# A change to a kernel

A Trainium2 kernel in Tile. Each change is traced through the code before it is run; then its result is given, and at the end why.

## The inputs

From the reference program:

~~~python
D_MODEL = 1024
BATCH = 1
SEQ = 1024
DEPTH = 1
DEC_BATCH = 8
DEC_SEQ = 4
PAST_LEN = 2048
PAGE_SIZE = 128
SSM_WIDTH = D_MODEL // 2
SSM_GROUP = 16
N_SSM_GROUPS = SSM_WIDTH // SSM_GROUP
SSM_STATE = 64
SSM_BLOCK = 128
HEAD_DIM = 64
ATTN_WIDTH = D_MODEL - SSM_WIDTH
N_HEADS = ATTN_WIDTH // HEAD_DIM
N_KV_HEADS = 2
GQA_GROUP = N_HEADS // N_KV_HEADS
Q_WIDTH = N_HEADS * HEAD_DIM
KV_WIDTH = N_KV_HEADS * HEAD_DIM
WINDOW = 128
ROPE_THETA = 500000.0
ROPE_DIM = HEAD_DIM // 4
N_MEM = 256
MEM_HEADS = 4
MEM_HEAD_DIM = D_MODEL // MEM_HEADS
D_FF = 2816
RMS_EPS = 1e-6
IN_WIDTH = SSM_WIDTH + Q_WIDTH + 2 * KV_WIDTH
NEG_INF = -1e30
kernel_name = "hymba_s5_swa_sink_macaron_memory_step"
_first_inputs = setup_inputs
_narrow_inputs = setup_inputs
~~~

The reference program's inputs, by name, type and shape:

~~~text
x_prompt: float32 [1, 1024, 1024]
x_sample: float32 [8, 4, 1024]
state_ssm_re: float32 [8, 32, 64]
state_ssm_im: float32 [8, 32, 64]
cache_swa_k: float32 [8, 128, 2, 64]
cache_swa_v: float32 [8, 128, 2, 64]
cache_mem_k: float32 [8, 256, 4, 256]
cache_mem_v: float32 [8, 256, 4, 256]
mem_prompt: float32 [1, 256, 1024]
ffn1_pre_g: float32 [1024]
ffn1_w_gate: float32 [1024, 2816]
ffn1_w_up: float32 [1024, 2816]
ffn1_w_down: float32 [2816, 1024]
ffn1_post_g: float32 [1024]
mix_pre_g: float32 [1024]
w_in: float32 [1024, 1280]
ssm_a_re: float32 [32, 64]
ssm_a_im: float32 [32, 64]
ssm_log_step: float32 [32]
ssm_b_re: float32 [32, 64, 16]
ssm_b_im: float32 [32, 64, 16]
ssm_c_re: float32 [32, 16, 64]
ssm_c_im: float32 [32, 16, 64]
ssm_d: float32 [512]
ssm_w_glu: float32 [512, 512]
ssm_b_glu: float32 [512]
attn_sinks: float32 [8]
ssm_out_g: float32 [512]
attn_out_g: float32 [512]
w_out: float32 [1024, 1024]
mix_post_g: float32 [1024]
mem_norm_g: float32 [1024]
w_mem_q: float32 [1024, 1024]
w_mem_k: float32 [1024, 1024]
w_mem_v: float32 [1024, 1024]
w_mem_o: float32 [1024, 1024]
xa_pre_g: float32 [1024]
xa_post_g: float32 [1024]
ffn2_pre_g: float32 [1024]
ffn2_w_gate: float32 [1024, 2816]
ffn2_w_up: float32 [1024, 2816]
ffn2_w_down: float32 [2816, 1024]
ffn2_post_g: float32 [1024]
~~~

## The kernel

This version passes the check below. Parts that the changes do not touch are left out, as marked.

~~~python
import math
import concourse.bass as bass
import concourse.tile as tile
from concourse import mybir
F32 = mybir.dt.float32
F32R = mybir.dt.float32r
I32 = mybir.dt.int32
AF = mybir.ActivationFunctionType
ALU = mybir.AluOpType
AX = mybir.AxisListType
PSUM = bass.MemoryType.PSUM
NT = 352
NP = 1024
NTOK = 1056
NH = 22
EPS = 1e-6
ORDER = (2, 0, 1)
P_ATT, P_SSM, P_U, P_GLU, P_MEM = 0, 10000, 20000, 25000, 30000
MAGIC = 12582912.0
PASSES = ((0, 0), (0, 1), (1, 0))
F_A = (0, 0, 1, 1)
G_FFN1_PRE, G_FFN1_POST, G_MIX_PRE, G_MIX_POST, G_XA_PRE, G_XA_POST, G_FFN2_PRE, G_FFN2_POST, G_MEM, G_CAT = range(10)
SP_W, SP_WS, SP_M, SP_C, SP_CS, SP_COS, SP_SIN, SP_N = 0, 64, 192, 320, 464, 592, 720, 848
def decoder_step(tc, a, o):
    nc = tc.nc
    v, sc, gp, pe, sy = nc.vector, nc.scalar, nc.gpsimd, nc.tensor, nc.sync
    def pool(name, side):
        return tc.alloc_tile_pool(name=name, bufs=1, side=side, reuse_waits="tile")
# ... lines 29 to 31 left out
    pbase = tc.alloc_tile_pool(name="pbase", bufs=1, space=PSUM)
    ps = [tc.alloc_tile_pool(name="psum", bufs=1, space=PSUM)]
# ... lines 34 to 36 left out
    def X(t, shape=(128, 8, NT), dtype=F32R):
        return xp[0].tile(list(shape), dtype, name=f"X{t}", tag=f"X{t}", bufs=2)
    def R(tag, shape, bufs=1, dtype=F32, p=None):
        return (p or rp[0]).tile(list(shape), dtype, name=tag, tag=tag, bufs=bufs)
    def K(i):
        return kp_.tile([128, 2816], F32, name=f"K{i}", tag=f"K{i}", bufs=1)
    def K8(i):
        return K(i).rearrange("p (k n) -> p k n", n=NT)
    def Q(n=NT):
        return sm.tile([128, NT], F32, name="q", tag="q", bufs=3)[:, :n]
    def S(n=NT):
        return sm.tile([128, NT], F32, name="sq", tag="sq", bufs=2)[:, :n]
    def tiny(w=8, tag="ti", bufs=12):
        return sm.tile([128, 8], F32, name=tag, tag=tag, bufs=bufs)[:, :w]
    turn = [ps[0]] * 6
    def bank():
        turn.append(turn.pop(0))
        return turn[-1].tile([128, 512], F32, name="mm", tag="mm", bufs=turn.count(turn[-1]))
    def pbank():
        return pbase.tile([128, 512], F32, name="px", tag="px", bufs=2)
    def wbank(tag, bufs=1):
        return ps[0].tile([128, 512], F32, name=tag, tag=tag, bufs=bufs)
    def at(base):
        tc.cur_priority = base
    def cload(p, name, shape):
        t = p.tile(shape, F32, name="c_" + name)
        sy.dma_start(t, a[name])
        return t
    def scratch(name, shape):
        return tc.dram_tile(shape, F32, name=name)
    def stage(src, raw=None, width=1024):
        if raw is None:
            raw = wp.tile([128, 1024], F32, name="raw", tag="raw", bufs=2)[:, :width]
        sy.dma_start(raw, src)
        return raw
    def loadw(src, raw=None, width=1024):
        if raw is None:
            raw = stage(src, width=width)
        w = wp.tile([128, 2, 1024], F32R, name="w", tag="w", bufs=6)[:, :, :width]
        sc.activation(w[:, 0], raw, AF.Copy)
        v.tensor_sub(w[:, 1], raw, w[:, 0].bitcast(F32))
        return w
    def mm3(p, w, col, x, k, first, last, n=NT):
        for i, (wa, xa) in enumerate(PASSES):
            pe.matmul(p, w[:, wa, col:col + 128], x[xa][:, k, :n],
                      start=first and i == 0, stop=last and i == 2)
    def total(n=NT):
        return sm.tile([128, NT], F32, name="tot", tag="tot", bufs=2)[:, :n]
    def addsq(tot, c, first, n=NT, eng=v):
        q = tot if first else S(n)
        sc.activation(q, c, AF.Square)
        if not first:
            eng.tensor_add(tot, tot, q)
    def sqsum(chunks, n=NT, eng=v):
        tot = total(n)
        for i, c in enumerate(chunks):
            addsq(tot, c, i == 0, n, eng)
        return tot
    def rsqrt(ms, y, t):
        v.tensor_scalar(y.bitcast(I32), ms.bitcast(I32), -0.5, float(0x5F1FFFF9), op0=ALU.mult, op1=ALU.add)
        v.scalar_tensor_tensor(t, y, -0.703952253, y, op0=ALU.mult, op1=ALU.mult)
        v.tensor_mul(t, t, ms)
        v.scalar_tensor_tensor(y, t, 0.703952253 * 2.38924456, y, op0=ALU.add, op1=ALU.mult)
        v.tensor_mul(t, y, y)
        v.tensor_mul(t, t, ms)
        v.tensor_scalar(ms, t, 0.375, -1.25, op0=ALU.mult, op1=ALU.add)
        v.tensor_mul(t, t, ms)
        v.scalar_tensor_tensor(y, t, 1.875, y, op0=ALU.add, op1=ALU.mult)
    def column(n):
        nb = -(-n // 128)
        w = -(-n // nb)
        return w, [min(m * w, n - w) for m in range(nb)]
    def spread_out(p, r, n):
        w, starts = column(n)
        for m, j in enumerate(starts):
            pe.matmul(p[:, 8 + j:8 + j + w], r[:w, m:m + 1].to_broadcast([w, 128]), ident[:w, :w],
                      start=True, stop=True)
        return p[:, 8:8 + n]
    def rstd(tot, n=NT, factor=1.0, tag="y", bufs=2, cols=None, p=None):
        w, starts = column(n)
        p = pbank() if p is None else p
        for m, j in enumerate(starts):
            pe.matmul(p[:w, m:m + 1], tot[:, j:j + w], ones[:, 0:1], start=True, stop=True)
        nb = len(starts)
        ms, r, t = tiny(nb), tiny(nb) if cols is None else cols, tiny(nb)
        v.tensor_scalar(ms[:w], p[:w, 0:nb], factor, EPS, op0=ALU.mult, op1=ALU.add)
        rsqrt(ms[:w], r[:w], t[:w])
        y = sm.tile([128, NT], F32, name=tag, tag=tag, bufs=bufs)[:, :n]
        sc.activation(y, spread_out(p, r, n), AF.Copy)
        return y
    def rstd_wide(tot, tag="y", bufs=2):
        p = pbank()[:, :NT]
        y = sm.tile([128, NT], F32, name=tag, tag=tag, bufs=bufs)
        pe.matmul(p, ones, tot, start=True, stop=True)
        v.tensor_scalar(tot, p, 1.0, EPS, op0=ALU.mult, op1=ALU.add)
        rsqrt(tot, y, S())
        return y
    def rstd_last(chunks):
        w, starts = column(NT)
        ps_ = [pbank(), pbank(), bank()]
        for k, c in enumerate(chunks):
            q = S()
            sc.activation(q, c, AF.Square)
            for p, j in zip(ps_, starts):
                pe.matmul(p[:w, 0:1], q[:, j:j + w], ones[:, 0:1], start=k == 0, stop=k == len(chunks) - 1)
        ms, r, t = tiny(3), tiny(3), tiny(3)
        for m, p in enumerate(ps_):
# ... lines 144 to 146 left out
    def split(x, hi, lo):
        sc.activation(hi, x, AF.Copy)
        v.tensor_sub(lo, x, hi.bitcast(F32))
    def gain(i, k):
        return gains[:, i * 8 + k:i * 8 + k + 1]
    def normed(x, gi, rs, hi, lo):
        t = Q()
        v.scalar_tensor_tensor(t, x, gi, rs, op0=ALU.mult, op1=ALU.mult)
        split(t, hi, lo)
    def half(hi, lo, h, gi, k):
        sc.activation(hi[:, k], h[:, k], AF.Copy, scale=gain(gi, k))
        v.scalar_tensor_tensor(lo[:, k], h[:, k], gain(gi, k), hi[:, k].bitcast(F32),
                               op0=ALU.mult, op1=ALU.subtract)
    def halves(t, h, gi):
        hi, lo = X(t), X(t)
        for k in range(8):
            half(hi, lo, h, gi, k)
        return hi, lo
    def pre_rstd(h, eng=v):
        return rstd(sqsum([h[:, k] for k in range(8)], eng=eng), tag="rs", bufs=3)
    def prenorm(t, h, gi, wide=False):
        hi, lo, tot = X(t), X(t), total()
        for k in range(8):
            half(hi, lo, h, gi, k)
            addsq(tot, h[:, k], k == 0)
        return hi, lo, (rstd_wide if wide else rstd)(tot, tag="rs", bufs=3)
    def postnorm(y, gi, resid, wide=False, last=False):
        ch = [y[:, k] for k in range(8)]
        rs = rstd_last(ch) if last else (rstd_wide if wide else rstd)(sqsum(ch))
        for k in range(8):
            v.scalar_tensor_tensor(y[:, k], y[:, k], gain(gi, k), rs, op0=ALU.mult, op1=ALU.mult)
            v.tensor_add(y[:, k], resid(k), y[:, k])
    def hidden(bufs):
        return R("hid", [128, 2, 2, NT], bufs, F32R)
    def gate_up(x, w, out):
        pg, pu = bank(), bank()
        for p, ww in ((pg, w[0]), (pu, w[1])):
            for k in range(8):
                mm3(p[:, :NT], ww, k * 128, x, k, k == 0, k == 7)
        s = R("sg", [128, NT], 2)
        v.tensor_mul(s, pg[:, :NT], x[2])
        sc.activation(s, s, AF.Silu)
        v.tensor_mul(s, s, pu[:, :NT])
        sc.dma_start(out, s)
    def down(wd, h, y, parts, rs=None, filler=lambda: None):
        for c0, n in parts:
            p = [bank() if c < 6 else pbank() for c in range(n)]
            for k in range(0, NH, 2):
# ... lines 195 to 200 left out
                else:
                    raw = wp.tile([128, 1024], F32, name="raw", tag="raw", bufs=2)
# ... lines 203 to 219 left out
    def slot(dtype=F32R):
        return xp[0].tile([128, 4, NT], dtype, name="xq", tag="xq", bufs=8)
# ... lines 222 to 224 left out
        def halves_of(name, x, to=None):
            hi, lo = to or (slot(), slot())
            sc.activation(hi, x, AF.Copy)
            v.tensor_sub(lo, x, hi.bitcast(F32))
            ops[name] = (hi, lo)
        def both(x):
            return x[:, 0:4], x[:, 4:8]
# ... lines 232 to 244 left out
    def pair_weights(src, j, raws, free):
# ... lines 246 to 250 left out
        def halves_of(name, x):
            if not free:
                w = wp.tile([128, 2, 2, 512], F32R, name="w", tag="w", bufs=6)
                free.extend((w[:, 0], w[:, 1]))
            w = ops[name] = free.pop(0)
            sc.activation(w[:, 0], x, AF.Copy)
            v.tensor_sub(w[:, 1], x, w[:, 0].bitcast(F32))
# ... lines 258 to 269 left out
    def pair_products(w, x, out, c21):
        def product(p, a_, b_, start):
            for k in range(4):
                for i, (wa, xa) in enumerate(PASSES):
                    pe.matmul(p, w[a_][:, wa, k * 128:k * 128 + 128], x[b_][xa][:, k],
                              start=start and k == 0 and i == 0, stop=k == 3 and i == 2, skip_group_check=True)
        pa, pb, pd = (bank()[:, :NT] for _ in range(3))
        p1, u, z = R("sg", [128, NT], 2), Q(), Q()
        product(pa, "a11", "b11", True)
        sc.activation(p1, pa, AF.Copy)
        yield
        product(pb, "a12", "b21", True)
        v.tensor_add(out[:, 0], p1, pb)
        product(pa, "s2", "t2", False)
        sc.activation(u, pa, AF.Copy)
        product(pd, "s1", "t1", True)
        product(pa, "s3", "t3", False)
        sc.activation(z, pa, AF.Copy)
# ... lines 288 to 294 left out
    def pair_gate_up(x, wg, wu, hs, home, filler=lambda: None):
        gs = K8(home).rearrange("p (i k) n -> p i k n", i=2)
        free, prev = [], None
        def raws(n):
            if n % 2:
                return [R("raw2", [128, 1024], 2) for _ in range(2)]
            return [wp.tile([128, 1024], F32, name="raw", tag="raw", bufs=2) for _ in range(2)]
        def finish(n, steps, h):
            next(steps)
            j, g = n // 2, gs[:, n // 2 % 2]
            if n % 2 == 0:
                sc.activation(g[:, 0:3], g[:, 0:3], AF.Silu)
            else:
                v.tensor_mul(h[:, 0:3], h[:, 0:3], g[:, 0:3])
                for i in range(2):
                    sc.dma_start(hs[i][:, 2 * j:2 * j + 2], h[:, 1:3] if i else h[:, 0::3])
            filler()
# ... lines 312 to 327 left out
    def norm_in_place(y, gi):
        rs = rstd_wide(sqsum([y[:, k] for k in range(8)]))
        for k in range(8):
            v.scalar_tensor_tensor(y[:, k], y[:, k], gain(gi, k), rs, op0=ALU.mult, op1=ALU.mult)
    def by_chunk(src):
        def get(k):
            x = total()
            sy.dma_start(x, src[:, k])
            return x
        return get
    gains = cload(const, "gains", [128, 88])
    r0 = wp.tile([128, 1024], F32, name="raw", tag="raw", bufs=2)
    def load_r0(i):
        sy.dma_start(r0[:, 512 * i:512 * i + 512], a["wg1"][0][:, 512 * i:512 * i + 512])
    def load_x(i, src, between=None):
        x = K8(i)
        for k in range(0, 8, 2):
            sy.dma_start(x[:, k:k + 2], src[:, k:k + 2])
            if between and k == 0:
                between()
        return x
    load_r0(0)
    raws = [r0]
    xr = {ORDER[0]: load_x(ORDER[0], a["xT"][ORDER[0]], lambda: load_r0(1))}
    k3 = K(3)
    raws += [stage(a["wu1"][0])] + [stage(a[n][1], k3[:, 1024 * i:1024 * i + 1024]) for i, n in enumerate(("wg1", "wu1"))]
    ident = cload(const, "ident", [128, 128])
    ones = const.tile([128, 128], F32, name="ones")
    v.memset(ones, 1.0 / 1024)
    rho = const.tile([128, 32], F32, name="rho")
# ... lines 358 to 365 left out
    def memory_kv(L):
        def half():
            return wp.tile([128, 2, 1024], F32R, name="w", tag="w", bufs=6).rearrange(
                "p a (b n) -> p (a b) n", n=256)
        hi, lo = half(), half()
        tot = sm.tile([128, NT], F32, name="tot", tag="tot", bufs=2)[:, :256]
        for f in range(2):
            raw = wp.tile([128, 1024], F32, name="raw", tag="raw", bufs=2).rearrange("p (k n) -> p k n", n=256)
            sy.dma_start(raw, a["memT"][:, 4 * f:4 * f + 4])
            for i in range(4):
                k = 4 * f + i
                sc.activation(hi[:, k], raw[:, i], AF.Copy, scale=gain(G_MEM, k))
                v.scalar_tensor_tensor(lo[:, k], raw[:, i], gain(G_MEM, k), hi[:, k].bitcast(F32),
                                       op0=ALU.mult, op1=ALU.subtract)
# ... lines 380 to 384 left out
        rc = const.tile([128, 2], F32, name="rc")
        rs = rstd(tot, 256, cols=rc)
        for c in range(8):
            w = loadw(a["w_mem_k"][c])
# ... lines 389 to 408 left out
    def ssm_prep():
        B = K(3)
        pos = [0]
        def take(n):
            r = B[:, pos[0]:pos[0] + n]
            pos[0] += n
            assert pos[0] <= 2816
            return r
        def tt(out, x, y, op=ALU.mult):
            v.tensor_tensor(out, x, y, op)
        def stt(out, x, s, y, op0, op1):
            v.scalar_tensor_tensor(out, x, s, y, op0=op0, op1=op1)
        def ts(out, x, s1, s2=None, op0=ALU.mult, op1=None):
            if s2 is None:
                v.tensor_scalar(out, x, s1, None, op0=op0)
            else:
                v.tensor_scalar(out, x, s1, s2, op0=op0, op1=op1)
        s1 = take(1)
        lre, lim = take(288), take(288)
        LR = lre.rearrange("p (g j) -> p g j", j=9)
        LI = lim.rearrange("p (g j) -> p g j", j=9)
        tbc, tbs = take(224), take(224)
        TBC = tbc.rearrange("p (k g) -> p k g", g=32)
        TBS = tbs.rearrange("p (k g) -> p k g", g=32)
# ... lines 433 to 449 left out
        def phase1():
# ... lines 451 to 475 left out
            S_ = [(-1) ** i / math.factorial(2 * i + 1) for i in range(8)][::-1]
            C_ = [(-1) ** i / math.factorial(2 * i) for i in range(9)][::-1]
# ... lines 478 to 540 left out
            R = s0[:, :256].rearrange("p (g b) -> p g b", b=8)
            Q = s0[:, 256:].rearrange("p (g b) -> p g b", b=8)
# ... lines 543 to 547 left out
        def double(T, tmp, k, gs, n):
            m = 1 << k
            bc, bs = (t[:, k, gs][:, None, :, None].to_broadcast([128, 2, n, m]) for t in (TBC, TBS))
            u = tmp[:, :2 * n * m].rearrange("p (z g m) -> p z g m", z=2, m=m)
            tt(T[:, :, :, m:2 * m], T[:, :, :, :m], bc)
            tt(u, T[:, :, :, :m], bs)
            tt(T[:, 0, :, m:2 * m], T[:, 0, :, m:2 * m], u[:, 1], ALU.subtract)
            tt(T[:, 1, :, m:2 * m], T[:, 1, :, m:2 * m], u[:, 0], ALU.add)
        def small_tables():
            pos[0] = base
            T = take(1024).rearrange("p (z g c) -> p z g c", z=2, c=16)
            tmp = take(512)
            v.memset(T[:, 0, :, 0], 1.0)
            v.memset(T[:, 1, :, 0], 0.0)
            for k in range(4):
                double(T, tmp, k, slice(0, 32), 32)
            for q in range(8):
                sc.dma_start(t16[q], T[:, :, 4 * q:4 * q + 4])
            sy.dma_start(t0[0], t16[0])
        def tables(q):
            pos[0] = base
            T = take(1024).rearrange("p (z g c) -> p z g c", z=2, c=128)
            tmp = take(512)
            if q < 7:
                sy.dma_start(t0[(q + 1) % 2], t16[q + 1])
            sc.activation(T[:, :, :, 0:16], t0[q % 2], AF.Copy)
            for k in range(4, 7):
                double(T, tmp, k, slice(4 * q, 4 * q + 4), 4)
            for i in range(4):
                sc.dma_start(spd[4 * q + i][:, SP_COS:SP_COS + 256].rearrange("p (z c) -> p z c", z=2), T[:, :, i])
        def groups(q):
# ... lines 579 to 582 left out
            bb, bb2, t64 = (take(64).rearrange("p (g h) -> p g h", h=16) for _ in range(3))
            gs = slice(4 * q, 4 * q + 4)
            cr = cre[:, gs][:, :, None].to_broadcast([128, 4, 16])
            ci = cim[:, gs][:, :, None].to_broadcast([128, 4, 16])
# ... lines 587 to 596 left out
            def j4(x, n):
                return x.rearrange("p g (j h) -> p g j h", h=16)[:, :, :n]
            for i in (0, 2):
                g = 4 * q + i
                def hb(x, n):
                    return x[:, i:i + 2][:, :, None, :].to_broadcast([128, 2, n, 16])
                def jb(x, n):
                    return x[:, g:g + 2, 0:n][:, :, :, None].to_broadcast([128, 2, n, 16])
# ... lines 605 to 609 left out
                tt(wt, wt, t2[:, :, 0:128], ALU.subtract)
                sc.activation(t2[0:64, :, 0:128], clx[0:64, :, 16:144], AF.Copy, scale=-1.0)
                sp = spp[g // 2]
                sc.dma_start(sp[:, :, SP_C:SP_C + 144], clx)
# ... lines 614 to 620 left out
                sc.activation(w8[:, :, 0:128], p3, AF.Copy)
                sc.activation(w8[:, :, 128:192], p3[:, :, 0:64], AF.Copy, scale=-1.0)
                sc.dma_start(sp[:, :, SP_W:SP_W + 192], w8)
                p = pbank()
                for n in range(2):
                    pe.matmul(p[:16, 128 * n:128 * n + 128], bb[:, i + n], clx[:, n, 0:128], start=True, stop=True)
                kp = sm.tile([128, 256], F32, name="kp", tag="tot", bufs=2)
                sc.activation(kp[:16], p[:16, 0:256], AF.Copy)
# ... lines 629 to 645 left out
    def post1(t, y, x=None):
        res = by_chunk(a["xT"][t]) if x is None else lambda k: x[:, k]
        postnorm(y, G_FFN1_POST, res)
        sc.dma_start(hd[0][t], y)
    def pre1(t, y):
        mid[t] = prenorm(t, y, G_MIX_PRE)
    def pre1_late(t, y, rs):
        mid[t] = halves(t, y, G_MIX_PRE) + (rs,)
    ta, tb, tc_ = ORDER
    h1 = [scratch(f"h1_{t}", [128, NH, NT]) for t in range(3)]
    w = wp.tile([128, 2, 1024], F32R, name="w", tag="w", bufs=6)
    for i in range(2):
        c = slice(512 * i, 512 * i + 512)
        sc.activation(w[:, 0, c], r0[:, c], AF.Copy)
        v.tensor_sub(w[:, 1, c], r0[:, c], w[:, 0, c].bitcast(F32))
    xa = halves(ta, xr[ta], G_FFN1_PRE)
    pre = [w] + [loadw(None, r) for r in raws[1:]]
    xa += (pre_rstd(xr[ta]),)
    prep = ssm_prep()
    def step(n=1):
        for _ in range(n):
            next(prep, None)
    for j in range(NH):
        ws = pre[2 * j:2 * j + 2] if j < 2 else (loadw(a["wg1"][j]), loadw(a["wu1"][j]))
        gate_up(xa, ws, h1[2][:, j])
        if j in (5, 9, 13, 17):
            step()
        if j == 3:
            for t in (tb, tc_):
                xr[t] = load_x(t, a["xT"][t])
                norm_in_place(xr[t], G_FFN1_PRE)
    y = K8(ta)
    down_steps = iter([1, 0] * 7)
    down(a["wd1"], h1[2], y, ((0, 8),), xa[2], lambda: step(next(down_steps, 0)))
    ops = pair_operands(xr[tb], xr[tc_], tc_, ta)
    seen, late = [], []
    def between():
        seen.append(1)
        if len(seen) == 12:
            post1(ta, y)
            late.append(pre_rstd(y))
        elif len(seen) > 0:
            step(2)
    pair_gate_up(ops, a["wg1"], a["wu1"], h1[:2], tb, between)
    xp[0].release()
    xp[0] = pool("x1b", "left")
    pre1_late(ta, y, late[0])
    for i, t in enumerate((tb, tc_)):
        y = K8((tc_, tb)[i])
        down(a["wd1"], h1[i], y, (((0, 8),), ((0, 4), (4, 4)))[i], filler=lambda: step(F_A[3]))
        if i:
            for _ in prep:
                pass
        marks[t] = tc.cur_priority
        post1(t, y, load_x((ta, 3)[i], a["xT"][t]))
        pre1(t, y)
    held = []
    def end():
        for p in (rp[0], kp_, xp[0], ps[0], *held, pbase, sm, wp, const):
            p.release()
    rp[0].release()
    mp = rp[0] = pool("m1", "right")
    vT = mp.tile([128, NTOK + 128], F32, name="vT")
    mask = cload(mp, "mask", [128, 256])
    sinks = cload(mp, "sinks", [128, 9])
    qT = mp.tile([128, 4, NTOK], F32, name="qT")
    k2, k0 = K(2), K(0)
    kz = k2[:, :2 * NTOK].rearrange("p (g n) -> p g n", g=2)
    k1 = K(1)
    rts = [k[:, 2 * NTOK:].rearrange("p (i n) -> p i n", i=2) for k in (k2, k1, k0)]
    uT = [k0[:, :2 * NTOK].rearrange("p (i n) -> p i n", i=2)]
    def proj(w, t, p=None):
        p = bank() if p is None else p
        for k in range(8):
            mm3(p[:, :NT], w, k * 128, mid[t], k, k == 0, k == 7)
        return p[:, :NT]
    after = tc.cur_priority
    at(marks[1] - 30)
    wq = [loadw(a["w_in"][c]) for c in range(4, 10)]
    gp.memset(kz[64:128, 0, :], 0.0)
    gp.memset(kz[0:64, 1, :], 0.0)
    swap = list(range(8, 16)) + list(range(8)) + list(range(16, 32))
    def rope(x, s, rt):
        v.stream_shuffle(s, x, swap)
        v.tensor_mul(s, s, rt[:, 1])
        v.tensor_mul(x, x, rt[:, 0])
    for t, rt in zip(ORDER, rts):
        cols = slice(t * NT, (t + 1) * NT)
        sy.dma_start(rt, a["rope"][t])
        p = [bank() for _ in wq]
        for k in range(8):
            for c in range(6):
                mm3(p[c][:, :NT], wq[c], k * 128, mid[t], k, k == 0, k == 7)
        for c in range(4):
            v.tensor_mul(qT[:, c, cols], p[c][:, :NT], mid[t][2])
        x, s = Q(), Q()
        v.tensor_mul(x, p[4][:, :NT], mid[t][2])
        v.tensor_mul(vT[:, cols], p[5][:, :NT], mid[t][2])
        rope(x, s, rt)
        v.tensor_add(kz[0:64, 0, cols], x[0:64], s[0:64])
        v.tensor_add(kz[64:128, 1, cols], x[64:128], s[64:128])
    tc.cur_priority = max(tc.cur_priority, after)
    for t, rt in zip(ORDER, rts):
        for c in range(4):
            x, s = qT[:, c, t * NT:(t + 1) * NT], Q()
            rope(x, s, rt)
            v.tensor_add(x, x, s)
    k3 = K(3)
    uT.append(k1[:, :2 * NTOK].rearrange("p (i n) -> p i n", i=2))
    pts = [k1[:, 2 * NTOK:2 * NTOK + 512], k3[:, 2048:2560]]
    sts = [k3[:, 1024 * i:1024 * i + 1024].rearrange("p (h s) -> p h s", h=4) for i in range(2)]
    fin = k3[:, 2560:2624].rearrange("p (q g) -> p q g", q=2)
    sc.dma_start(o["pk"][0:64], kz[0:64, 0, NP - 128:NTOK])
    sc.dma_start(o["pk"][64:128], kz[64:128, 1, NP - 128:NTOK])
    sc.dma_start(o["pv"], vT[:, NP - 128:NTOK])
    ps[0].release()
    ps[0] = tc.alloc_tile_pool(name="psw", bufs=1, space=PSUM)
    base = tc.cur_priority
    at(base + P_ATT)
    def softmax_tail(sct, nh, mx, sk, width):
        nm, den, es = (tiny(8, "ta", 16) for _ in range(3))
        v.tensor_scalar(nm[:, :nh], mx[:, :nh], -1.0, None, op0=ALU.mult)
        for h in range(nh):
            sc.activation(sct[:, h], sct[:, h], AF.Exp, bias=nm[:, h:h + 1], scale=1.0, accum_out=den[:, h:h + 1])
        v.tensor_add(es[:, :nh], sk, nm[:, :nh])
        sc.activation(es[:, :nh], es[:, :nh], AF.Exp)
        v.tensor_add(den[:, :nh], den[:, :nh], es[:, :nh])
        v.reciprocal(den[:, :nh], den[:, :nh])
        for h in range(nh):
            v.tensor_scalar(sct[:, h], sct[:, h], den[:, h:h + 1], None, op0=ALU.mult)
    for b in range(9):
        n = 128 if b < 8 else 32
        p = wbank("ac", 2)
        pe.transpose(p[:n, 0:128], vT[:, b * 128:b * 128 + n], ident)
        at_ = b * 128 if b < 8 else NTOK
        sc.activation(vT[:n, at_:at_ + 128], p[:n, 0:128], AF.Copy)
    def scores(b, half):
        k0, w = (b - 1) * 128, 256
        if b == 0:
            k0, w = 0, 128
        sts.append(sts.pop(0))
        st = sts[-1][:, :, :w]
        mx = tiny(4, "ta", 16)
        qs = slice(b * 128, b * 128 + 128)
        for i in range(2):
            c = 2 * half + i
            p = wbank("ac", 2)
            pp = p[:, :2 * w].rearrange("p (g s) -> p g s", g=2)
            pe.matmul(pp, qT[:, c, qs], kz[:, :, k0:k0 + w], start=True, stop=True)
            for g in range(2):
                h = 2 * c + g
                v.tensor_tensor_reduce(out=st[:, 2 * i + g], in0=pp[:, g], in1=mask[:, 256 - w:256], scale=0.125,
                                       scalar=sinks[:, h:h + 1], op0=ALU.add, op1=ALU.max,
                                       accum_out=mx[:, 2 * i + g:2 * i + g + 1])
        softmax_tail(st, 4, mx, sinks[:, 4 * half:4 * half + 4], w)
        return b, half, st, k0, w, qs
    def combine(b, half, st, k0, w, qs):
        po = wbank("po")
        nb = w // 128
        for kb in range(nb):
            p = wbank("ac", 2)
            for g in range(2):
                for i in range(2):
                    pe.transpose(p[:, g * 256 + i * 128:g * 256 + i * 128 + 128],
                                 st[:, 2 * i + g, kb * 128:kb * 128 + 128], ident)
            pts.append(pts.pop(0))
            pt = pts[-1]
            (sc.activation(pt, p, AF.Copy) if kb else v.tensor_copy(pt, p))
            blk = k0 // 128 + kb
            for g in range(2):
                pe.matmul(po[64 * g:64 * g + 64, :256], vT[:, blk * 128 + 64 * g:blk * 128 + 64 * g + 64],
                          pt[:, g * 256:g * 256 + 256], start=kb == 0, stop=kb == nb - 1, tile_position=(0, 64 * g))
        for i in range(2):
            sc.activation(qT[:, 2 * half + i, qs], po[:, 128 * i:128 * i + 128], AF.Copy)
    def attend(blocks):
        held = None
        for b in blocks:
            for half in range(2):
                now = scores(b, half)
                if held:
                    combine(*held)
                held = now
        combine(*held)
    attend((5, 6, 7))
    mark = tc.cur_priority
    at(base + P_U)
    wu = [loadw(a["w_in"][c]) for c in range(4)]
    for t in ORDER:
        for c in range(4):
            v.tensor_mul(uT[c // 2][:, c % 2, t * NT:(t + 1) * NT], proj(wu[c], t, pbank()), mid[t][2])
    xp[0].release()
    sp_ = xp[0] = pool("s1", "left")
    def L(tag, shape, bufs=1):
        return sp_.tile(list(shape), F32, name=tag, tag=tag, bufs=bufs)
    s0, s4 = L("s0", [128, 256]), L("s4", [128, 256])
    sy.dma_start(s0, a["s0"][:, 0:256])
    sy.dma_start(s4, rd)
    def ssm():
        s4g = s4.rearrange("p (g b) -> p g b", b=8)
        perm = cload(sp_, "perm", [128, 128])
        us = L("us", [128, 8, 8, 16])
        gp.memset(us[:8, :, 4:8, :], 0.0)
        U, YT, YS = {}, {}, {}
        def gather(j):
            u = uT[j // 2][:, j % 2]
            ut = L("ut", [128, 8, 8, 16])
            for q in range(2):
                p = wbank("su")
                for i in range(4):
                    tau = 7 - (4 * q + i)
                    pe.transpose(p[:, i * 128:i * 128 + 128], u[:, tau:NP:8], ident)
                sc.activation(ut[:, :, 4 * q:4 * q + 4, :].rearrange("p g i h -> p i g h"),
                              p.rearrange("p (i g h) -> p i g h", i=4, h=16), AF.Copy)
            ug = U[j] = L("ug", [128, 8, 136], 2)
            for q in range(2):
                p = wbank("su")
                for i in range(4):
                    pe.transpose(p[:, i * 128:i * 128 + 128],
                                 ut[:, 4 * q + i].rearrange("p i h -> p (i h)"), ident)
                sc.activation(ug[:, 4 * q:4 * q + 4, 0:128], p.rearrange("p (g c) -> p g c", g=4), AF.Copy)
            p = wbank("su")
            for t in range(4):
                pe.transpose(p[:8, (3 - t) * 128:(3 - t) * 128 + 128], u[:, NP + t:NTOK:4], ident)
            sc.activation(us[:8, :, 0:4, :].rearrange("p g i h -> p i g h"),
                          p[:8].rearrange("p (i g h) -> p i g h", i=4, h=16), AF.Copy)
            p = wbank("su")
            for g in range(8):
                pe.transpose(p[:, g * 8:g * 8 + 8], us[:8, g].rearrange("p i h -> p (i h)"), ident[:8, :8])
            v.tensor_copy(ug[:, :, 128:136], p[:, :64].rearrange("p (g b) -> p g b", b=8))
        def advance(j, pr):
            ug, g0 = U[j], 8 * j + 2 * pr
            sp = L("sp", [128, 2, SP_N], 3)
            sy.dma_start(sp, spp[g0 // 2])
            p = wbank("sab")
            A = p[:, 0:256].rearrange("p (i c) -> p i c", c=128)
            Bq = p[:, 256:512].rearrange("p (i c) -> p i c", c=128)
            x, y, z = (L(n, [128, 2, 128]) for n in ("zx", "zy", "z"))
            zz = [L(f"zz{i}", [128, 2, 129], 2) for i in range(2)]
            for i in range(2):
                u = ug[:, 2 * pr + i, 0:128]
                pe.matmul(A[:, i], sp[:, i, SP_W:SP_W + 128], u, start=True, stop=True)
                pe.matmul(Bq[:, i], sp[:, i, SP_WS:SP_WS + 128], u, start=True, stop=True)
            v.tensor_mul(x, A, sp[:, :, SP_COS:SP_COS + 128])
            v.tensor_mul(y, Bq, sp[:, :, SP_SIN:SP_SIN + 128])
# ... lines 890 to 897 left out
        def emit(j, pr, sp, zz):
            ug, g0 = U[j], 8 * j + 2 * pr
            if pr == 0:
                YT[j] = L("yt", [128, 8, 8, 16])
                YS[j] = L("ys", [8, 4, 8, 16])
            py = wbank("sy")
            for i in range(2):
                g = g0 + i
                ub = ug[:, 2 * pr + i, 128:136]
                pe.matmul(py[:, 384 + 8 * i:392 + 8 * i], sp[:, i, SP_W:SP_W + 128], ub, start=True, stop=True)
                ys = py[:8, 256 + 64 * i:320 + 64 * i]
                pe.matmul(ys, ub, sp[:, i, SP_M + 64:SP_M + 128], start=True, stop=False)
                pe.matmul(ys, s0[:, g * 8:g * 8 + 8], sp[:, i, SP_C + 16:SP_C + 80], start=False, stop=True)
                Y = py[:, i * 128:i * 128 + 128]
                pe.matmul(Y, ug[:, 2 * pr + i, 0:128], sp[:, i, SP_M:SP_M + 128], start=True, stop=False)
                pe.matmul(Y, zz[0][:, i, 0:128], sp[:, i, SP_C + 16:SP_C + 144], start=False, stop=False)
                pe.matmul(Y, zz[1][:, i, 0:128], sp[:, i, SP_CS:SP_CS + 128], start=False, stop=True)
            gs = slice(2 * pr, 2 * pr + 2)
            sc.activation(YT[j][:, :, gs, :].rearrange("p t g h -> p g t h"),
                          py[:, :256].rearrange("p (g t h) -> p g t h", g=2, h=16), AF.Copy)
# ... lines 918 to 922 left out
        def spread(j):
            u = uT[j // 2][:, j % 2]
            d = gains[:, 80 + j:81 + j]
            p = wbank("su")
            for t in range(4):
                pe.transpose(p[:, t * 8:t * 8 + 8], YS[j][:, t].rearrange("p k h -> p (k h)"), ident[:8, :8])
            uu = u[:, NP:NTOK].rearrange("p (b t) -> p t b", t=4)
            v.scalar_tensor_tensor(uu, uu, d, p[:, :32].rearrange("p (t b) -> p t b", t=4), op0=ALU.mult, op1=ALU.add)
            for q in range(2):
                p = wbank("su")
                for i in range(4):
                    pe.transpose(p[:, i * 128:i * 128 + 128],
                                 YT[j][:, 4 * q + i].rearrange("p g h -> p (g h)"), ident)
                uu = u[:, 0:NP].rearrange("p (c t) -> p t c", t=8)[:, 4 * q:4 * q + 4]
                v.scalar_tensor_tensor(uu, uu, d, p.rearrange("p (t c) -> p t c", t=4), op0=ALU.mult, op1=ALU.add)
        pairs = [(j, pr) for j in range(4) for pr in range(4)]
        gather(0)
        held = advance(0, 0)
        for n, (j, pr) in enumerate(pairs):
            if pr == 2 and j < 3:
                gather(j + 1)
            now = advance(*pairs[n + 1]) if n < 15 else None
            emit(*held)
            held = now
            if pr == 3:
                spread(j)
                if j == 1:
                    sc.activation(uT[0], uT[0], AF.Gelu_apprx_tanh)
        p = wbank("su")
        pe.matmul(p[:, :32], ident, fin[:, 0], start=True, stop=False)
        pe.matmul(p[:, :32], perm, fin[:, 1], start=False, stop=True)
        fo = L("z", [128, 32])
        v.tensor_copy(fo, p[:, :32])
        sc.dma_start(o["p_state"], fo)
        sc.dma_start(o["s_state"], s4)
    at(base + P_SSM)
    ssm()
    at(base + P_MEM)
    wgl = [loadw(a["w_glu"][i]) for i in range(2)]
    memory_kv(L)
    at(mark)
    kc, vc, smask = L("kc", [128, 8, 128]), L("vc", [128, 8, 128]), L("smask", [128, 2, 160])
    sy.dma_start(kc, a["swa_kT"])
    sy.dma_start(vc, a["swa_v"])
    sy.dma_start(smask, a["smask"])
    def swa_sample():
        qb = L("qb", [128, 8, 32])
        gp.memset(qb, 0.0)
        kn = L("kn", [128, 32])
        for g in range(2):
            r = slice(64 * g, 64 * g + 64)
            for c in range(4):
                gp.tensor_copy(qb[r, :, 16 * g + 4 * c:16 * g + 4 * c + 4],
                               qT[r, c, NP:NTOK].rearrange("p (b t) -> p b t", t=4))
            gp.tensor_copy(kn[r], kz[r, g, NP:NTOK])
        p = wbank("ac", 2)
        ps_ = p[:, :320].rearrange("p (f s) -> p f s", f=2)
        for b in range(8):
            r = slice(32 * (b % 4), 32 * (b % 4) + 32)
            pe.matmul(ps_[r, b // 4, 0:128], qb[:, b], kc[:, b], start=True, stop=True,
                      tile_position=(0, 32 * (b % 4)))
        for b in range(8):
            r = slice(32 * (b % 4), 32 * (b % 4) + 32)
            pe.matmul(ps_[r, b // 4, 128:160], qb[:, b], kn, start=True, stop=True,
                      tile_position=(0, 32 * (b % 4)))
        st, mx = L("sst", [128, 2, 160]), tiny(8, "ta", 16)
        for f in range(2):
            v.tensor_tensor_reduce(out=st[:, f], in0=ps_[:, f], in1=smask[:, f], scale=0.125,
                                   scalar=sinks[:, 8:9], op0=ALU.add, op1=ALU.max, accum_out=mx[:, f:f + 1])
        softmax_tail(st, 2, mx, sinks[:, 8:9].to_broadcast([128, 2]), 160)
        p1, p2 = wbank("ac", 2), wbank("po")
        for f in range(2):
            pe.transpose(p1[:, f * 128:f * 128 + 128], st[:, f, 0:128], ident)
            pe.transpose(p2[:32, f * 128:f * 128 + 128], st[:, f, 128:160], ident)
        t1, t2 = L("t1", [128, 256]), L("t2", [128, 256])
        v.tensor_copy(t1, p1[:, :256])
        v.tensor_copy(t2[:32], p2[:32, :256])
        p = wbank("ac", 2)
        for b in range(8):
            f, r4 = b // 4, 32 * (b % 4)
            r = slice(r4, r4 + 32)
            pe.matmul(p[r, f * 128:f * 128 + 128], t1[:, f * 128 + r4:f * 128 + r4 + 32], vc[:, b],
                      start=True, stop=False, tile_position=(0, r4))
            pe.matmul(p[r, f * 128:f * 128 + 128], t2[:32, f * 128 + r4:f * 128 + r4 + 32], vT[:32, NTOK:NTOK + 128],
                      start=False, stop=True, tile_position=(0, r4))
        ot = L("t1", [128, 256])
        v.tensor_copy(ot, p[:, :256])
        p = wbank("ac", 2)
        for f in range(2):
            pe.transpose(p[:, f * 128:f * 128 + 128], ot[:, f * 128:f * 128 + 128], ident)
        for f in range(2):
            for g in range(2):
                r = slice(64 * g, 64 * g + 64)
                for c in range(4):
                    v.tensor_copy(
                        qT[r, c, NP + 16 * f:NP + 16 * f + 16].rearrange("p (b t) -> p b t", t=4),
                        p[r, f * 128:f * 128 + 128].rearrange("p (b e c t) -> p b e c t", b=4, e=2, c=4)[:, :, g, c])
    arms = {}
    def arm(t):
        arms[t] = rstd(sqsum([qT[:, c, t * NT:(t + 1) * NT] for c in range(4)]), factor=2.0, tag="rs", bufs=3,
                       p=wbank("ac", 2))
    swa_sample()
    arm(2)
    attend((0, 1, 2))
    arm(0)
    attend((3, 4))
    arm(1)
# ... lines 1030 to 1033 left out
    ps[0] = tc.alloc_tile_pool(name="psum2", bufs=1, space=PSUM)
    pmm = ps[0]
    held.append(pmm)
    ps[0] = tc.alloc_tile_pool(name="psg", bufs=1, space=PSUM)
    turn[:] = [pmm] * 2 + [ps[0]] * 4
# ... lines 1039 to 1041 left out
    def cat(t, f):
        cols = slice(t * NT, (t + 1) * NT)
        return [qT[:, c, cols] for c in range(4)] if f else [uT[j // 2][:, j % 2, cols] for j in range(4)]
    def cat_norm(t, f, rs):
        for n, x in enumerate(cat(t, f)):
            k = 4 * f + n
            q = Q()
            v.scalar_tensor_tensor(q, x, gain(G_CAT, k), rs, op0=ALU.mult, op1=ALU.mult)
            split(q, mixed[t][0][:, k], mixed[t][1][:, k])
# ... lines 1051 to 1088 left out
    def project(src, xs, order, done, before=lambda t: None, filler=lambda: None, ks=range(8)):
        res = [loadw(src[c]) for c in range(4)]
        for t in order:
            before(t)
            y = K8(ys.pop(0))
            for c in range(8):
                w = res[c] if c < 4 else loadw(src[c])
                p = bank()
                for k in ks:
                    mm3(p[:, :NT], w, k * 128, xs[t], k, k == ks[0], k == ks[-1])
                if len(xs[t]) == 3:
                    v.tensor_mul(y[:, c], p[:, :NT], xs[t][2])
                else:
# ... lines 1102 to 1104 left out
    def resid(src):
        def get(k):
            x = Q()
            sy.dma_start(x, src[:, k])
            return x
        return get
    xa, cx, xn = {}, {}, {}
    def after_out(t, y):
        postnorm(y, G_MIX_POST, resid(hd[0][t]), True)
        sc.dma_start(hd[1][t], y)
        xa[t] = prenorm(t, y, G_XA_PRE, True)
    k1 = K(1)
    mk = k1[:, :2048].rearrange("p (k m) -> p k m", k=8)
# ... lines 1118 to 1122 left out
    ps[0] = tc.alloc_tile_pool(name="psx", bufs=1, space=PSUM)
    turn[:] = [pmm] * 2
    k0 = K(0)
    mv = k0[:, :2048].rearrange("p (m n) -> p m n", m=2)
    sy.dma_start(mv, o["pmv"])
    def mem_prompt(t, qx):
        hi, lo = cx[t]
        n = NT if t < 2 else NP - 2 * NT
        for hp in range(2):
            for c0 in range(0, n, 128):
                bs = min(128, n - c0)
                p = wbank("cs", 2)
                for i in range(2):
                    for d in range(2):
# ... lines 1137 to 1139 left out
                nm, den = tiny(2, "ta", 16), tiny(2, "ta", 16)
                v.tensor_reduce(nm[:bs], p[:bs].rearrange("p (i m) -> p i m", i=2), AX.X, ALU.max, negate=True)
                v.tensor_scalar(nm[:bs], nm[:bs], 1.0 / 16, None, op0=ALU.mult)
                e = R("P", [128, 2, 256], 2)
                for i in range(2):
                    sc.activation(e[:bs, i], p[:bs, i * 256:i * 256 + 256], AF.Exp, bias=nm[:bs, i:i + 1],
                                  scale=1.0 / 16, accum_out=den[:bs, i:i + 1])
                v.reciprocal(den[:bs], den[:bs])
                for i in range(2):
# ... lines 1149 to 1151 left out
                for m in range(2):
                    for i in range(2):
                        pe.transpose(p4[:, m, i, :bs], e[:bs, i, m * 128:m * 128 + 128], ident[:bs, :bs])
                pts.append(pts.pop(0))
                pt = pts[-1]
                v.tensor_copy(pt[:, :, :, :bs], p4[:, :, :, :bs])
                p = wbank("cv").rearrange("p (k q) -> p k q", k=4)
                for i in range(2):
                    for d in range(2):
                        k = 2 * (2 * hp + i) + d
                        for m in range(2):
                            pe.matmul(p[:, 2 * i + d, :bs], mv[:, m, k * 128:k * 128 + 128], pt[:, m, i, :bs],
                                      start=m == 0, stop=m == 1)
                ks, cs = slice(4 * hp, 4 * hp + 4), slice(c0, c0 + bs)
                sc.activation(hi[:, ks, cs], p[:, :, :bs], AF.Copy)
                v.tensor_sub(lo[:, ks, cs], p[:, :, :bs], hi[:, ks, cs].bitcast(F32))
    def mem_sample(qx):
        hi, lo = cx[2]
        c0 = NP - 2 * NT
        def spread(src):
            z = R("qz", [128, 1056], 2)
            gp.memset(z, 0.0)
            for h in range(4):
                v.tensor_copy(z[:, h * 256:h * 256 + 288].rearrange("p (b x) -> p b x", x=36)[:, :, 0:4],
                              src[:, h].rearrange("p (b t) -> p b t", t=4))
            return z[:, 0:1024].rearrange("p (h b c) -> p h b c", h=4, c=32)
        def sweep(p, src, z):
            for d in range(2):
                for b in range(8):
                    m = R("kv", [128, 4, 256], 2)
                    sy.dma_start(m, src[b, d])
                    for h in range(4):
                        pe.matmul(p[32 * h:32 * h + 32, 0:256], z[d][:, h, b], m[:, h],
                                  start=d == 0 and b == 0, stop=d == 1 and b == 7, tile_position=(0, 32 * h))
                    yield
        z = [spread(qx[:, d::2, c0:NT]) for d in range(2)]
        yield
        p = wbank("sw")
        yield from sweep(p, a["mem_kT"], z)
        p = p[:, 0:256]
        nm, den = tiny(1, "tq", 2), tiny(1, "tq", 2)
        v.tensor_reduce(nm, p, AX.X, ALU.max, negate=True)
        v.tensor_scalar(nm, nm, 1.0 / 16, None, op0=ALU.mult)
        e = Q(256).rearrange("p (m k) -> p m k", m=2)
        sc.activation(e.rearrange("p m k -> p (m k)"), p, AF.Exp, bias=nm, scale=1.0 / 16, accum_out=den)
        v.reciprocal(den, den)
        v.tensor_scalar(e, e, den, None, op0=ALU.mult)
        p = wbank("sw")
        for m in range(2):
            pe.transpose(p[:, m * 128:m * 128 + 128], e[:, m], ident)
        z = [spread(p[:, m * 128:m * 128 + 128].rearrange("p (h c) -> p h c", h=4)) for m in range(2)]
        p = wbank("sw")
        yield from sweep(p, a["mem_v"], z)
        e = Q(256).rearrange("p (m k) -> p m k", m=2)
        v.tensor_copy(e.rearrange("p m k -> p (m k)"), p[:, 0:256])
        p = wbank("sw")
        for d in range(2):
            pe.transpose(p[:, d * 128:d * 128 + 128], e[:, d], ident)
# ... lines 1210 to 1214 left out
    def step():
        for g in sample:
            next(g, None)
    def after_q(t, y):
        cx[t] = (X(t), X(t))
        if t == 2:
            sample.append(mem_sample(y))
            step()
        mem_prompt(t, y)
    project(a["w_mem_q"], xa, ORDER, after_q, filler=step)
    def drain(t):
        while t == 2 and next(sample[0], 0) is None:
            pass
    def last_norm(t, y):
        postnorm(y, G_XA_POST, resid(hd[1][t]), True)
        sc.dma_start(hd[2][t], y)
        if t == 0:
            xn[t] = prenorm(t, y, G_FFN2_PRE, True)
            return
        norm_in_place(y, G_FFN2_PRE)
        xn[t] = y
    rest = []
    def after_o(t, y):
        if t == 0:
            last_norm(t, y)
        else:
            rest.append((t, y))
    project(a["w_mem_o"], cx, (0, 1, 2), after_o, drain, step)
    ps[0].release()
    ps[0] = tc.alloc_tile_pool(name="psf", bufs=1, space=PSUM)
# ... lines 1245 to 1247 left out
    def finish2(t, y, home=None):
        if home is None:
            res = by_chunk(hd[2][t])
        else:
            x = load_x(home, hd[2][t])
            res = lambda k: x[:, k]
        postnorm(y, G_FFN2_POST, res, last=t == 2)
        for k in range(0, 8, 2):
            sc.dma_start(o["yT"][t, :, k:k + 2], y[:, k:k + 2])
# ... lines 1257 to 1273 left out
def _layout(i):
# ... lines 1275 to 1277 left out
    def wl(w, m=128):
        k, n = w.shape
        return c(w.reshape(k // 128, 128, n // m, m).transpose(2, 1, 0, 3).reshape(n // m, 128, k // 128 * m))
    def vec(x):
        return x.reshape(-1, 128).T
# ... lines 1283 to 1302 left out
    def rows2(re, im):
        return np.concatenate([re, im], 0)
# ... lines 1305 to 1319 left out
    pos = np.concatenate([np.arange(1024), np.tile(2048 + np.arange(4), 8)]).astype(f)
    inv = f(500000.0) ** (-np.arange(8, dtype=f) * f(2.0 / 16))
    ang = pos[None, :] * inv[:, None]
    rope = np.zeros((2, 128, NTOK), f)
    rope[0] = 1.0
    for r in (0, 64):
# ... lines 1326 to 1329 left out
    ok = np.where(s < 128, s >= q, s - 128 <= q)
    d["mask"] = np.where(ok, 0.0, -1e30).astype(f)
    r = np.arange(128)
    b4, t = r // 32, r % 4
# ... lines 1334 to 1350 left out
_OUTS = {"yT": (3, 128, 8, NT), "p_state": (128, 32), "s_state": (128, 256), "pk": (128, 160), "pv": (128, 160),
         "pmk": (128, 8, 256), "pmv": (128, 2, 1024), "skc": (8, 124, 128), "svc": (8, 124, 128)}
def _unlay(r):
    import numpy as np
    c = np.ascontiguousarray
    y = r["yT"].transpose(0, 3, 2, 1).reshape(NTOK, 1024)
    ps = r["p_state"].reshape(2, 64, 32).transpose(0, 2, 1)
    ss = r["s_state"].reshape(2, 64, 32, 8).transpose(0, 3, 2, 1)
    def new(n):
        return r[n][:, 128:].T.reshape(8, 4, 2, 64)
    return (c(y[:1024].reshape(1, 1024, 1024)), c(y[1024:].reshape(8, 4, 1024)),
            c(ps[0][None]), c(ps[1][None]),
            c(r["pk"][:, :128].T.reshape(1, 128, 2, 64)), c(r["pv"][:, :128].T.reshape(1, 128, 2, 64)),
            c(r["pmk"].transpose(2, 1, 0).reshape(1, 256, 4, 256)),
            c(r["pmv"].transpose(1, 0, 2).reshape(1, 256, 4, 256)),
            c(ss[0]), c(ss[1]),
            np.concatenate([r["skc"].reshape(8, 124, 2, 64), new("pk")], 1),
            np.concatenate([r["svc"].reshape(8, 124, 2, 64), new("pv")], 1))
def kernel(**inputs):
    import numpy as np
    import concourse.bacc as bacc
    from concourse.bass_utils import run_bass_kernel_spmd
    arrays = _layout({n: np.asarray(x) for n, x in inputs.items()})
    nc = bacc.Bacc("TRN2", target_bir_lowering=False, num_devices=1)
    a = {n: nc.dram_tensor(n, x.shape, F32, kind="ExternalInput").ap() for n, x in arrays.items()}
    o = {n: nc.dram_tensor("o_" + n, s, F32, kind="ExternalOutput").ap() for n, s in _OUTS.items()}
    with tile.TileContext(nc, schedule_with_timeline_sim=True) as tc:
        decoder_step(tc, a, o)
    r = run_bass_kernel_spmd(nc, [{n: x for n, x in arrays.items()}], core_ids=[0]).results[0]
    return _unlay({n: r["o_" + n] for n in _OUTS})
~~~

## The check

Each version is built for the chip and then run in the instruction-level simulator with its race detector on. The run must end, and the outputs must be finite and agree with the reference within bounds. A version can fail by a data race, a semaphore race, a deadlock, NaN or inf, wrong values, a read of memory that it has not written, or a refusal by the build. The simulator fills memory that was never written with NaN and refuses most reads of bytes that still belong to an earlier tile. Tile gives a tile its slot at its first write; tiles of one tag take their slots in the order in which the code first writes them, while other ready work may be reordered; a deadlock over slots is found when the kernel is built.

## Change 1, to the kernel above

~~~diff
--- before.py
+++ after.py
@@ -710,7 +710,7 @@
     sinks = cload(mp, "sinks", [128, 9])
     qT = mp.tile([128, 4, NTOK], F32, name="qT")
     k2, k0 = K(2), K(0)
-    kz = k2[:, :2 * NTOK].rearrange("p (g n) -> p g n", g=2)
+    kT = k2[:, :NTOK]
     k1 = K(1)
     rts = [k[:, 2 * NTOK:].rearrange("p (i n) -> p i n", i=2) for k in (k2, k1, k0)]
     uT = [k0[:, :2 * NTOK].rearrange("p (i n) -> p i n", i=2)]
@@ -722,8 +722,6 @@
     after = tc.cur_priority
     at(marks[1] - 30)
     wq = [loadw(a["w_in"][c]) for c in range(4, 10)]
-    gp.memset(kz[64:128, 0, :], 0.0)
-    gp.memset(kz[0:64, 1, :], 0.0)
     swap = list(range(8, 16)) + list(range(8)) + list(range(16, 32))
     def rope(x, s, rt):
         v.stream_shuffle(s, x, swap)
@@ -742,8 +740,7 @@
         v.tensor_mul(x, p[4][:, :NT], mid[t][2])
         v.tensor_mul(vT[:, cols], p[5][:, :NT], mid[t][2])
         rope(x, s, rt)
-        v.tensor_add(kz[0:64, 0, cols], x[0:64], s[0:64])
-        v.tensor_add(kz[64:128, 1, cols], x[64:128], s[64:128])
+        v.tensor_add(kT[:, cols], x, s)
     tc.cur_priority = max(tc.cur_priority, after)
     for t, rt in zip(ORDER, rts):
         for c in range(4):
@@ -753,10 +750,10 @@
     k3 = K(3)
     uT.append(k1[:, :2 * NTOK].rearrange("p (i n) -> p i n", i=2))
     pts = [k1[:, 2 * NTOK:2 * NTOK + 512], k3[:, 2048:2560]]
-    sts = [k3[:, 1024 * i:1024 * i + 1024].rearrange("p (h s) -> p h s", h=4) for i in range(2)]
+    sts = [x.rearrange("p (h s) -> p h s", h=4)
+           for x in (k3[:, 0:1024], k3[:, 1024:2048], k2[:, NTOK:NTOK + 1024])]
     fin = k3[:, 2560:2624].rearrange("p (q g) -> p q g", q=2)
-    sc.dma_start(o["pk"][0:64], kz[0:64, 0, NP - 128:NTOK])
-    sc.dma_start(o["pk"][64:128], kz[64:128, 1, NP - 128:NTOK])
+    sc.dma_start(o["pk"], kT[:, NP - 128:NTOK])
     sc.dma_start(o["pv"], vT[:, NP - 128:NTOK])
     ps[0].release()
     ps[0] = tc.alloc_tile_pool(name="psw", bufs=1, space=PSUM)
@@ -791,7 +788,9 @@
             c = 2 * half + i
             p = wbank("ac", 2)
             pp = p[:, :2 * w].rearrange("p (g s) -> p g s", g=2)
-            pe.matmul(pp, qT[:, c, qs], kz[:, :, k0:k0 + w], start=True, stop=True)
+            for g in range(2):
+                r = slice(64 * g, 64 * g + 64)
+                pe.matmul(pp[:, g], qT[r, c, qs], kT[r, k0:k0 + w], start=True, stop=True, tile_position=(64 * g, 0))
             for g in range(2):
                 h = 2 * c + g
                 v.tensor_tensor_reduce(out=st[:, 2 * i + g], in0=pp[:, g], in1=mask[:, 256 - w:256], scale=0.125,
@@ -818,14 +817,14 @@
         for i in range(2):
             sc.activation(qT[:, 2 * half + i, qs], po[:, 128 * i:128 * i + 128], AF.Copy)
     def attend(blocks):
-        held = None
+        held = []
         for b in blocks:
             for half in range(2):
-                now = scores(b, half)
-                if held:
-                    combine(*held)
-                held = now
-        combine(*held)
+                held.append(scores(b, half))
+                if len(held) == 3:
+                    combine(*held.pop(0))
+        for x in held:
+            combine(*x)
     attend((5, 6, 7))
     mark = tc.cur_priority
     at(base + P_U)
@@ -974,7 +973,7 @@
             for c in range(4):
                 gp.tensor_copy(qb[r, :, 16 * g + 4 * c:16 * g + 4 * c + 4],
                                qT[r, c, NP:NTOK].rearrange("p (b t) -> p b t", t=4))
-            gp.tensor_copy(kn[r], kz[r, g, NP:NTOK])
+            gp.tensor_copy(kn[r], kT[r, NP:NTOK])
         p = wbank("ac", 2)
         ps_ = p[:, :320].rearrange("p (f s) -> p f s", f=2)
         for b in range(8):
~~~

### Trace

1. The hunks, in order.
- `kz` ([128, 2, 1056], columns 0..2111 of `k2`) becomes `kT = k2[:, :NTOK]`, columns 0..1055.
- The two GpSimd memsets on the zero halves of `kz` are removed.
- Two 64-partition adds become one: `v.tensor_add(kT[:, cols], x, s)`.
- `sts` gains a third buffer, `k2[:, NTOK:NTOK + 1024]`; the two `pk` stores become one.
- In `scores`, one matmul into `pp` becomes two with 64 contraction rows, `tile_position=(64 * g, 0)`, both into the same tile `p` of tag "ac".
- `attend` holds up to three score sets instead of two.
- `kn[r]` is copied from `kT[r, NP:NTOK]`.

2. Is every byte of `kT` written before it is read? The loop runs t = 2, 0, 1 with `cols` = 704..1055, 0..351, 352..703, on all 128 partitions. Together these cover 0..1055. The readers are the `pk` store (896..1055), the score matmuls and the `kn` copy (1024..1055). For b = 0 the keys are 0..127, for b = 5 they are 512..767, and for b = 7 they are 768..1023. All are written by `v.tensor_add(kT[:, cols], x, s)`.

3. What goes with the memsets? They zeroed `kz[64:128, 0]` and `kz[0:64, 1]` so that a full 128-row contraction picked out one head per key group. The new matmuls slice rows with `r`, so no zero half is read. The memsets were also early writes into the new `k2` tile. Its first write is now `sy.dma_start(rt, a["rope"][t])` for t = 2 or the add, and Tile gives the slot at that write. GpSimd keeps its later work: `us`, `qb`, `kn` and `qz`. `qb` still has `gp.memset(qb, 0.0)`.

4. Does the third score buffer overlap anything live? `k2` has 2816 columns. `kT` is 0..1055, the new buffer is 1056..2079, and `rts[0] = k2[:, 2 * NTOK:]` is 2112..2815, which is 704 = 2 × 352. The three ranges are disjoint. The buffer is read only through `st[:, :, :w]`, and each `st[:, 2 * i + g]` is first written by `tensor_tensor_reduce`. No pool grows.

5. Rotation of `sts` against the deeper hold, with A, B, C the three buffers, in `attend((5, 6, 7))`:
- Calls 1, 2, 3 take A, B, C through `sts.append(sts.pop(0))`. At length 3, `combine` runs for call 1 and releases A in program order.
- Call 4 takes A, then combine of call 2 (B). Call 5 takes B, then combine of call 3 (C).
- Call 6 takes C, then combine of call 4. The tail combines calls 5 and 6.
No buffer is rewritten before its combine is traced. `attend((0, 1, 2))` starts again at A after six rotations. `attend((3, 4))` makes four calls, combines at calls 3 and 4, then drains two.

6. Does the later combine disturb `qT`? `combine` writes `qT[:, 2 * half + i, qs]`, which among the `scores` calls only its own `scores(b, half)` reads. `arm(0)` reads columns 0..351, inside blocks 0..2, after the tail loop `for x in held: combine(*x)`. `arm(1)` reads 352..703, blocks 2..5, all combined by then.

7. Can slots deadlock? `scores` returns no PSUM tile. Each "ac" tile (bufs 2) is consumed by the two `tensor_tensor_reduce` calls inside the same call. Tag "ta" has 16 slots, and each call takes 1 + 3 = 4 tiles, all last read inside `softmax_tail`. The hold carries only a view of `k2` or `k3`, so it pins no extra slot.

8. Values of the new matmuls. The old product gave `pp[:, g]` as the sum over rows 64g..64g+63 of q times k, since the other rows were zero. The new one contracts `qT[r, c, qs]` ([64, 128]) with `kT[r, k0:k0 + w]` ([64, w]) over exactly those rows. The output is [128, w]. The row position 0 or 64 matches the start partition of both operands, and column position 0 matches the output's start. Each matmul has `start=True, stop=True`. The second clears the written-bits of the bank but not the first one's data, and nothing accumulates afterwards. Run apart in time, the two would give the old scores.

9. Where do the two matmuls write, and what orders them? `p = wbank("ac", 2)` is [128, 512] fp32, 2 KiB per partition, one bank. For b = 5, w = 256: g = 0 writes columns 0..255 and g = 1 writes 256..511. For b = 0, w = 128: columns 0..127 and 128..255. Both cover partitions 0..127, so all four quadrants of the one bank are shared. The matmuls sit next to each other on TensorE, one at row tile (0, 0) and one at (64, 0). The Trainium skill, "PSUM — Partial Sum Buffer", states that different row tiles cannot access one bank at the same time and that software must synchronise them. It reports a measured collision error for such writes at 4 or more fp32 columns, and states that disjoint columns of a bank do not help. The Trainium skill, "TensorE: Matmul & The Clock Gate", states that matmuls on distinct row groups run concurrently, starting a few nanoseconds apart, although they start and end in program order. Program order therefore does not keep these two apart in time.

10. Does any line insert a wait between them? The two outputs are disjoint columns, so no data dependency joins them. Tile gives two TensorE instructions into one bank queue order only. The loop `for g in range(2)` has no manual dependency and allocates no second tile. The second matmul's inputs are ready when the first's are, since both come from the same adds. The two writes into one bank are left unordered in time, first in `scores(5, 0)`, i = 0, and then on every later trip.

11. Remaining places. The `pk` store moves [128, 160], matching `"pk": (128, 160)`, with the same contents as the two old halves. The `kn[r]` copy keeps equal partitions on both sides. The merged add has both inputs starting at partition 0. Lines left out of `emit`, `advance` and later phases are not guessed at; the finding of step 10 rests on printed lines.

12. Weighing. Coverage, rotation, slots and values close. The one fault is the pair of row-tiled matmuls into one "ac" bank, whose two writes nothing orders in time. It should be reported as a PSUM bank conflict at the first `scores` call. A refusal at build time or a detector that lets the pair through is less likely. The forecast is a data race.

Verdict before the run: it fails with a data race (chance of passing: 17 in 100).

### Result

The version failed with a data race.

~~~text
PsumBankConflict: PSUM bank conflict (core 0): PE WRITE(ac_8591) and the earlier PE WRITE(ac_8591) both use PSUM bank 3, partitions 0-31, and nothing orders them: the earlier instruction is PE instruction #5064 and engine PE is only synchronized with PE instructions through #5062. PSUM collision: two Tensor Engine matmuls from different row tiles (stationary operands at SBUF partitions 0 and 64, tiling mode 64x128) write the same PSUM bank quadrant (partitions 0-127 and 0-127) without ordering. The PE array runs different row tiles of one tiling mode concurrently; on trn2 this is NRT error 1004 (PSUM_COLLISION) at 4 or more fp32 columns per matmul and silently wrong sums at 1-2 columns.
Prior Instruction I-8592 :  PE Matmult wait:S[Activation_49]>=634 out=[dt.float32@ac_8591_set:[[512, 128], [1, 256]]] in=[dt.float32@K2_7974_set+512:[[2816, 64], [1, 256]], dt.float32@qT_7973_set+640:[[4224, 64], [1, 128]]] start_tensor_calc=True stop_tensor_calc=True tile_size=(64, 128) tile_position=(0, 0) 
Current Instruction I-8593 :  PE Matmult out=[dt.float32@ac_8591_set+256:[[512, 128], [1, 256]]] in=[dt.float32@K2_7974_set+180736:[[2816, 64], [1, 256]], dt.float32@qT_7973_set+270976:[[4224, 64], [1, 128]]] start_tensor_calc=True stop_tensor_calc=True tile_size=(64, 128) tile_position=(64, 0)  update:S[PE_49]+=2
~~~

## Trying a fix

Step 10 found this. I-8592 and I-8593 are the `g` = 0 and `g` = 1 matmuls of `scores`, from row tiles (0, 0) and (64, 0), at `ac_8591` columns 0 and 256, in bank 3. The earlier one is PE #5064, and engine PE is synchronized only through #5062. Each row tile needs its own bank.

~~~diff
--- before.py
+++ after.py
@@ -787,12 +787,10 @@
         for i in range(2):
             c = 2 * half + i
-            p = wbank("ac", 2)
-            pp = p[:, :2 * w].rearrange("p (g s) -> p g s", g=2)
             for g in range(2):
                 r = slice(64 * g, 64 * g + 64)
-                pe.matmul(pp[:, g], qT[r, c, qs], kT[r, k0:k0 + w], start=True, stop=True, tile_position=(64 * g, 0))
-            for g in range(2):
+                p = wbank("ac", 2)[:, :w]
+                pe.matmul(p, qT[r, c, qs], kT[r, k0:k0 + w], start=True, stop=True, tile_position=(64 * g, 0))
                 h = 2 * c + g
-                v.tensor_tensor_reduce(out=st[:, 2 * i + g], in0=pp[:, g], in1=mask[:, 256 - w:256], scale=0.125,
+                v.tensor_tensor_reduce(out=st[:, 2 * i + g], in0=p, in1=mask[:, 256 - w:256], scale=0.125,
                                        scalar=sinks[:, h:h + 1], op0=ALU.add, op1=ALU.max,
                                        accum_out=mx[:, 2 * i + g:2 * i + g + 1])
~~~

Each matmul fills its own "ac" bank. A slot is reused only after the `tensor_tensor_reduce` that read it, which itself waited for the matmul, so writes from different row tiles to one bank are ordered. The tag stays at two slots, so the printed tags keep six banks plus two of "px". Four tiles per call pass through two slots, each with one immediate reader, so no deadlock is expected. What remains is a fault hidden behind the first, perhaps in the deeper hold. Chance of passing: 88 in 100.

The patched version passed the check.

The pass confirms that separate "ac" tiles close the reported pair, and that the rest of the change, deeper hold included, holds in the simulator; the patched version was not run on a chip. It cures the fault. The cause's "Each row tile needs its own bank" is too strict: a wait between the writes would also do. Given up is buffering: a call takes four "ac" tiles instead of two, so the second trip of `i` waits for the first trip's reduces.

## Why change 1 failed

The rule comes from the Trainium skill, "PSUM — Partial Sum Buffer": different row tiles must not access one bank at the same time, and software has to synchronise them. Disjoint columns give no protection. The kernel before the change issued one full-height matmul against the zero-padded `kz`, so it had no row tiles there. A chip would be harmed too: at 256 columns per matmul that page reports the collision error, status 1004 (not run on a chip here).

The trace in hindsight. Steps 9 and 10 decided it, and both hold. The message confirms the place forecast, `scores(5, 0)` with i = 0. Step 10's claim about what Tile orders between two TensorE writes rested on builder behaviour, not on a printed line; the missing wait on the second matmul agrees with it. The result settles step 12's doubts: the build accepted the kernel and the detector reported the pair. The patched version changes only the tiles in `scores` and the order of its matmuls and reduces, so its pass supports steps 2 to 6 in the simulator. Step 7 counted slots for two "ac" tiles per call; with four, the kernel still built and ran without a deadlock.

To carry over. When matmuls have different row values in `tile_position`, as after splitting a full-height matmul, check which PSUM bank and quadrants each one writes. Different row tiles writing the same bank and quadrant at the same time collide even at disjoint columns, so keep their outputs apart, for example in separate PSUM tiles, or have a wait order the writes.
